# A change to a kernel

A Trainium2 kernel in Tile. Each change is traced through the code before it is run; then its result is given, and at the end why.

## The inputs

From the reference program:

~~~python
D_MODEL = 1024
BATCH = 1
SEQ = 2048
DEPTH = 1
CHUNK = 64
D_MIX = D_MODEL
D_LRU = D_MIX // 2
D_ATTN = D_MIX - D_LRU
HEAD_DIM = 64
N_ATTN_HEADS = D_ATTN // HEAD_DIM
LRU_BLOCKS = 8
LRU_BLOCK_W = D_LRU // LRU_BLOCKS
CONV_W = 4
LRU_C = 8.0
Q_BLOCK = 128
N_IN = 2 * D_LRU + 4 * D_ATTN + N_ATTN_HEADS
DEEPNORM_ALPHA = (2.0 * DEPTH) ** 0.25
DEEPNORM_BETA = (8.0 * DEPTH) ** -0.25
LN_EPS = 1e-5
NEG_INF = -1e30
kernel_name = "hymba_rglru_fox_adaln_deepnorm"
_first_inputs = setup_inputs
_narrow_inputs = setup_inputs
~~~

The reference program's inputs, by name, type and shape:

~~~text
x: float32 [1, 2048, 1024]
c: float32 [1, 1024]
w_ada: float32 [1, 1024, 3072]
b_ada: float32 [1, 3072]
w_in: float32 [1, 1024, 3080]
b_fgate: float32 [1, 8]
conv_w: float32 [1, 4, 512]
conv_b: float32 [1, 512]
w_gate_a: float32 [1, 8, 64, 64]
b_gate_a: float32 [1, 512]
w_gate_x: float32 [1, 8, 64, 64]
b_gate_x: float32 [1, 512]
lru_lambda: float32 [1, 512]
norm_lru: float32 [1, 512]
norm_attn: float32 [1, 512]
w_out: float32 [1, 1024, 1024]
ln_gain: float32 [1, 1024]
ln_bias: float32 [1, 1024]
~~~

## The kernel

This version passes the check below. Parts that the changes do not touch are left out, as marked.

~~~python
import math
from contextlib import ExitStack
import concourse.bass as bass
import concourse.tile as tile
from concourse import mybir
from concourse.bass_isa import ReduceOp
from concourse.masks import make_identity
from concourse._compat import with_exitstack
F16 = mybir.dt.float16
F32 = mybir.dt.float32
F32R = mybir.dt.float32r
AF = mybir.ActivationFunctionType
ALU = mybir.AluOpType
AX = mybir.AxisListType
PSUM = bass.MemoryType.PSUM
DRAM = bass.MemoryType.DRAM
P = 128
S = 2048
D = 1024
C = 512
H = 8
DH = 64
KT = D // P
TT = S // P
NC = 4
CH = 512
EPS = 1e-5
ALPHA = 2.0 ** 0.25
TINY = 1e-30
RS = 2.0 ** 10
LN64 = 6.0 * math.log(2.0)
@with_exitstack
def hybrid_mixer(
# ... lines 34 to 37 left out
    w_ada: bass.AP,
    b_ada: bass.AP,
    w_in: bass.AP,
    b_fgate: bass.AP,
# ... lines 42 to 49 left out
    norm_attn: bass.AP,
    w_out: bass.AP,
    ln_gain: bass.AP,
    ln_bias: bass.AP,
    out: bass.AP,
    dbg=None,
):
# ... lines 57 to 59 left out
    w_ada = w_ada[0]
    w_in = w_in[0]
    w_out = w_out[0]
    con = ctx.enter_context(tc.tile_pool(name="con", bufs=1))
    sb = ctx.enter_context(tc.tile_pool(name="sb", bufs=1))
    dr = ctx.enter_context(tc.tile_pool(name="dr", bufs=1, space=DRAM))
    def cst(shape, name, dt=F32):
        return con.tile(shape, dt, name=name, tag=name)
    def big(shape, dt, name):
        return sb.tile(shape, dt, name=name, tag="S", bufs=5)
    def r4(shape, name, dt=F32):
        return sb.tile(shape, dt, name=name, tag="r4", bufs=7)
    def t2(shape, name, dt=F32):
        return sb.tile(shape, dt, name=name, tag="t2", bufs=10)
    def sm(shape, name, dt=F32):
        return sb.tile(shape, dt, name=name, tag="sm", bufs=32)
    def mm(o, l, r, st, sp, chk=False):
        nc.tensor.matmul(o, lhsT=l, rhs=r, start=st, stop=sp, skip_group_check=chk)
    kd = dr.tile([H, P, S], F16, name="kd", tag="kd")
    kb = dr.tile([H, 68, S], F16, name="kb", tag="kb")
    vd = dr.tile([S, C], F32, name="vd", tag="vd")
    yf = dr.tile([4, P, S], F32, name="yf", tag="yf")
    qd = dr.tile([H, P, S], F16, name="qd", tag="qd")
    zd = dr.tile([S, C], F32, name="zd", tag="zd")
    yd = dr.tile([4, P, 2, S], F16, name="yd", tag="yd")
    wod = dr.tile([KT, P, 2, D], F16, name="wod", tag="wod")
    ident = cst([P, P], "ident")
    make_identity(nc, ident)
    ident16 = cst([P, P], "ident16", F16)
    nc.vector.tensor_copy(ident16, ident)
    identb = cst([P, P], "identb", F16)
    nc.vector.tensor_scalar(identb, ident, 32768.0, None, ALU.mult)
    ones = cst([P, P], "ones")
    nc.vector.memset(ones, 1.0)
    scr = r4([P, P], "scr")
    nc.vector.memset(scr, 0.0)
    nc.gpsimd.affine_select(out=scr, in_=scr, compare_op=ALU.is_ge, fill=-60000.0, base=0,
                            pattern=[[-1, P]], channel_multiplier=1)
    maskn = cst([P, P], "maskn", F16)
    nc.vector.tensor_copy(maskn, scr)
    tri = cst([P, P], "tri")
    nc.gpsimd.affine_select(out=tri, in_=ones, compare_op=ALU.is_ge, fill=0.0, base=0,
                            pattern=[[1, P]], channel_multiplier=-1)
    epsc = cst([P, 1], "epsc")
# ... lines 104 to 106 left out
    NV = 72
    vrow = r4([NV, P], "vrow")
    parts = [(c, 8), (b_ada, 24), (conv_w, 16), (conv_b, 4), (b_gate_a, 4), (b_gate_x, 4),
             (lru_lambda, 4), (norm_lru, 4), (norm_attn, 4)]
    o = 0
    for ap, n in parts:
        flat = ap[0] if len(ap.shape) == 2 else ap[0].rearrange("k n -> (k n)")
        nc.scalar.dma_start(vrow[o:o + n, :], flat.rearrange("(a b) -> a b", b=P))
        o += n
    bfg = cst([P, H], "bfg")
    nc.scalar.dma_start(bfg, b_fgate.partition_broadcast(P) if len(b_fgate.shape) == 1 else b_fgate[0].partition_broadcast(P))
    def all_max(col):
        r = sm([P, 1], "am")
        nc.gpsimd.partition_all_reduce(r, col, channels=P, reduce_op=ReduceOp.max)
        return r
    def absmax_of(src, axis=AX.X):
        col = sm([P, 1], "amc")
        nc.vector.tensor_reduce(out=col, in_=src, axis=axis, op=ALU.max, apply_absolute_value=True)
        r = all_max(col)
        g = sm([P, 1], "amg")
        nc.vector.tensor_scalar(g, r, TINY, None, ALU.max)
        return g
    hT_ctx = ExitStack()
    ps1 = ExitStack()
    pj = ps1.enter_context(tc.tile_pool(name="pj", bufs=4, space=PSUM))
    pg = ps1.enter_context(tc.tile_pool(name="pg", bufs=2, space=PSUM))
    pt = ps1.enter_context(tc.tile_pool(name="pt", bufs=2, space=PSUM))
    vcol = cst([P, NV], "vcol")
    pv = pt.tile([P, CH], F32, name="pv", tag="pt")
# ... lines 136 to 140 left out
    g_col = vcol[:, 64:72]
    cact = cst([P, KT], "cact")
    nc.scalar.activation(cact, c_col, AF.Silu)
    w_ada_v = w_ada.rearrange("(k p) n -> k p n", p=P)
    def ada_acc(col0, name):
        acc = r4([P, D], name)
        for k in range(KT):
            w = r4([P, D], "wada")
            nc.sync.dma_start(w, w_ada_v[k, :, col0:col0 + D])
            if k == 0:
                nc.vector.tensor_scalar(acc, w, cact[:, 0:1], None, ALU.mult)
            else:
                nc.vector.scalar_tensor_tensor(acc, w, cact[:, k:k + 1], acc, ALU.mult, ALU.add)
        return acc
    def ada_cols(acc):
        ps = pt.tile([P, CH], F32, name="pada", tag="pt")
        for m in range(KT):
            mm(ps[:, m:m + 1], acc[:, m * P:(m + 1) * P], ones[:, 0:1], m == 0, m == KT - 1, True)
        return ps
    def ln_stats(halves, eps):
        st = sm([P, 2, 6], "bst")
# ... lines 162 to 164 left out
        nc.vector.bn_aggr(mv, st)
        ve = sm([P, 1], "ve")
        nc.vector.tensor_scalar(ve, mv[:, 1:2], eps, None, ALU.add)
        rs = sm([P, 1], "rs")
        nc.gpsimd.tensor_tensor(out=rs, in0=ve, in1=mhalf[:, 0:1], op=ALU.pow)
        nm = sm([P, 1], "nm")
        nc.vector.scalar_tensor_tensor(nm, mv[:, 0:1], -1.0, rs, ALU.mult, ALU.mult)
        return rs, nm
    def load_x(ci):
        xs = []
        for i in range(4):
            t = ci * 4 + i
            hv = [t2([P, CH], f"xt{g}") for g in range(2)]
            for g in range(2):
                nc.sync.dma_start(hv[g], x[t * P:(t + 1) * P, g * CH:(g + 1) * CH])
            xs.append(hv)
        return xs
    def norm_x(xs):
        for hv in xs:
            rs, nm = ln_stats(hv, EPS)
            for g in range(2):
                nc.gpsimd.tensor_scalar(hv[g], hv[g], rs, nm, ALU.mult, ALU.add)
    a_scale = ada_acc(D, "acc_scale")
    Acol = cst([P, KT], "Acol")
    ps = ada_cols(a_scale)
    nc.vector.scalar_tensor_tensor(Acol, ps[:, 0:KT], 1.0, bada_col[:, 8:16], ALU.add, ALU.add)
    xs = load_x(0)
    norm_x(xs)
    a_shift = ada_acc(0, "acc_shift")
    Bcol = cst([P, KT], "Bcol")
    ps = ada_cols(a_shift)
    nc.vector.tensor_tensor(Bcol, ps[:, 0:KT], bada_col[:, 0:8], ALU.add)
    ma = sm([P, 1], "ma")
    nc.vector.tensor_reduce(out=ma, in_=Acol, axis=AX.X, op=ALU.max, apply_absolute_value=True)
    mb = sm([P, 1], "mb")
    nc.vector.tensor_reduce(out=mb, in_=Bcol, axis=AX.X, op=ALU.max, apply_absolute_value=True)
    bd = sm([P, 1], "bd")
    nc.vector.scalar_tensor_tensor(bd, ma, 32.0, mb, ALU.mult, ALU.add)
    bda = all_max(bd)
    ish = cst([P, 1], "ish")
    nc.vector.tensor_scalar(ish, bda, TINY, 2.0 ** -14, ALU.max, ALU.mult)
    sh = cst([P, 1], "sh")
    nc.vector.reciprocal(sh, ish)
    nc.vector.tensor_scalar(Acol, Acol, sh, None, ALU.mult)
    nc.vector.tensor_scalar(Bcol, Bcol, sh, None, ALU.mult)
    hT = [sb.tile([P, 2, S], F16, name=f"hT{k}", tag="H", bufs=8) for k in range(KT)]
    def make_h(ci, xs):
        sl = slice(ci * CH, (ci + 1) * CH)
        for k in range(KT):
            ps = pt.tile([P, CH], F32, name="ptr", tag="pt")
            ks = slice((k % 4) * P, (k % 4 + 1) * P)
            for i in range(4):
                nc.tensor.transpose(ps[:, i * P:(i + 1) * P], xs[i][k // 4][:, ks], ident)
            hf = sb.tile([P, CH], F32, name="hf", tag="xr", bufs=5)
            nc.scalar.activation(hf, ps, AF.Identity, scale=Acol[:, k:k + 1], bias=Bcol[:, k:k + 1])
            nc.vector.tensor_copy(hT[k][:, 0, sl], hf)
            nc.vector.tensor_tensor(hT[k][:, 1, sl], hf, hT[k][:, 0, sl], ALU.subtract)
    def norm_scalars(am, top, name):
        sc = con.tile([P, 2], F32, name=name, tag=name)
        nc.vector.tensor_scalar(sc[:, 1:2], am, 1.0 / top, None, ALU.mult)
        nc.vector.reciprocal(sc[:, 0:1], sc[:, 1:2])
        return sc
    w_in_v = w_in.rearrange("(k p) n -> p k n", p=P)
    def wh(shape, name):
        return sb.tile(shape, F16, name=name, tag="wh", bufs=6)
    def load_T(col0, name):
        raw = r4([P, KT, P], "wraw")
        nc.sync.dma_start(raw, w_in_v[:, :, col0:col0 + P])
        am = absmax_of(raw, AX.XY)
        sc = norm_scalars(am, RS, f"sc_{name}")
        u = cst([P, 1], f"u_{name}")
        nc.vector.tensor_tensor(u, sc[:, 1:2], ish, ALU.mult)
        w = wh([P, 2, KT, P], "wT")
        nc.scalar.activation(w[:, 0], raw, AF.Copy, scale=sc[:, 0:1])
        nc.vector.scalar_tensor_tensor(w[:, 1], raw, sc[:, 0:1], w[:, 0], ALU.mult, ALU.subtract)
        return w, u
    def load_N(col0, name):
        raws, cols = [], sm([P, 4], "amn")
        for q in range(4):
            raw = r4([P, 2, CH], "wraw")
            nc.sync.dma_start(raw, w_in_v[:, 2 * q:2 * q + 2, col0:col0 + CH])
            nc.vector.tensor_reduce(out=cols[:, q:q + 1], in_=raw, axis=AX.XY, op=ALU.max,
                                    apply_absolute_value=True)
            raws.append(raw)
        am = absmax_of(cols)
        sc = norm_scalars(am, RS, f"sc_{name}")
        u = cst([P, 1], f"u_{name}")
        nc.vector.tensor_tensor(u, sc[:, 1:2], ish, ALU.mult)
        ws = []
        for q in range(4):
            w = wh([P, 2, 2, CH], "wN")
            nc.scalar.activation(w[:, 0], raws[q], AF.Copy, scale=sc[:, 0:1])
            nc.vector.scalar_tensor_tensor(w[:, 1], raws[q], sc[:, 0:1], w[:, 0], ALU.mult, ALU.subtract)
            ws.append(w)
        return ws, u
    def proj_T(w, chunks):
        pss = [pj.tile([P, CH], F32, name="pp", tag="pj") for _ in chunks]
        for k in range(KT):
            for hl in range(2):
                for (ps, ci) in zip(pss, chunks):
                    mm(ps, w[:, 0, k, :], hT[k][:, hl, ci * CH:(ci + 1) * CH], k == 0 and hl == 0, False)
            for (ps, ci) in zip(pss, chunks):
                mm(ps, w[:, 1, k, :], hT[k][:, 0, ci * CH:(ci + 1) * CH], False, k == KT - 1)
        return pss
    def proj_N(ws, tt, extra=None):
        ps = pj.tile([P, CH], F32, name="pn", tag="pj")
        ts = slice(tt * P, (tt + 1) * P)
        for k in range(KT):
            w = ws[k // 2]
            mm(ps, hT[k][:, 0, ts], w[:, 0, k % 2, :], k == 0, False)
            mm(ps, hT[k][:, 0, ts], w[:, 1, k % 2, :], False, False)
            if extra is not None:
                extra(k, 0, tt)
            mm(ps, hT[k][:, 1, ts], w[:, 0, k % 2, :], False, k == KT - 1)
            if extra is not None:
                extra(k, 1, tt)
        return ps
    def log1p_exp(dst, z, n):
        a = t2([P, n], "la")
        nc.vector.scalar_tensor_tensor(a, z, -1.0, z, ALU.mult, ALU.max)
        e = t2([P, n], "le")
        nc.scalar.activation(e, a, AF.Exp, scale=-1.0)
# ... lines 287 to 306 left out
    def load_gates():
        for nm, ap in (("a", w_gate_a), ("x", w_gate_x)):
            raw = t2([P, 4, P], "graw")
            nc.vector.memset(raw, 0.0)
            for e in range(2):
                nc.sync.dma_start(raw[e * DH:(e + 1) * DH, :, e * DH:(e + 1) * DH],
                                  ap[0].rearrange("(j e) a b -> e a j b", e=2)[e])
            hl = r4([P, 2, 4, P], f"gw{nm}", F32R)
            hi, lo = hl[:, 0], hl[:, 1]
            nc.scalar.copy(hi, raw)
            nc.vector.tensor_tensor(lo, raw, hi, ALU.subtract)
            gw[nm] = (hi, lo)
    XL = [big([P, S + 3], F32, f"XL{j}") for j in range(4)]
# ... lines 320 to 322 left out
    def lru_conv(ci, j):
        X = XL[j]
        b0 = ci * CH
        xc = t2([P, CH], "xc")
        nc.scalar.activation(xc, X[:, b0 + 3:b0 + CH + 3], AF.Identity, scale=cwus[j][:, 3:4], bias=cb_col[:, j:j + 1])
        for k in range(3):
            nc.vector.scalar_tensor_tensor(xc, X[:, b0 + k:b0 + k + CH], cwus[j][:, k:k + 1], xc, ALU.mult, ALU.add)
        xh = t2([P, CH], "xh", F32R)
        nc.scalar.copy(xh, xc)
        xl = t2([P, CH], "xl", F32R)
        nc.gpsimd.tensor_tensor(out=xl, in0=xc, in1=xh, op=ALU.subtract)
        return xc, xh, xl
    def lru_gates(ci, j, xc, xh, xl):
        res = []
        for nm, bc in (("a", ba_col), ("x", bx_col)):
            g = pg.tile([P, CH], F32, name="pgate", tag="pg")
# ... lines 339 to 349 left out
        sl = slice(ci * CH, (ci + 1) * CH)
        a = t2([P, CH], "aa")
        nc.scalar.activation(a, r, AF.Exp, scale=L8n[:, j:j + 1])
        nc.scalar.activation(r, r, AF.Tanh, scale=L8p[:, j:j + 1])
# ... lines 354 to 362 left out
    def lru_sumsq(ci):
        sl = slice(ci * CH, (ci + 1) * CH)
        ss = t2([P, CH], "ss")
        nc.gpsimd.tensor_tensor(out=ss, in0=XL[0][:, sl], in1=XL[0][:, sl], op=ALU.mult)
        for j in range(1, 4):
            s2 = t2([P, CH], "s2")
            nc.gpsimd.tensor_tensor(out=s2, in0=XL[j][:, sl], in1=XL[j][:, sl], op=ALU.mult)
            nc.gpsimd.tensor_tensor(out=ss, in0=ss, in1=s2, op=ALU.add)
        return ss
    def lru_norm(ci, ss):
        sl = slice(ci * CH, (ci + 1) * CH)
        ps = pt.tile([P, CH], F32, name="pss", tag="pt")
        mm(ps, ones, ss, True, True)
        rb = t2([P, CH], "rb")
        nc.scalar.activation(rb, ps, AF.Sqrt, scale=1.0 / C, bias=epsc)
        nc.vector.reciprocal(rb, rb)
        for j in range(4):
            nc.vector.tensor_tensor(XL[j][:, sl], XL[j][:, sl], rb, ALU.mult)
    def lru_gen():
        last = None
        for ci in range(NC):
            for jp in range(2):
                js = (2 * jp, 2 * jp + 1)
                cv = [lru_conv(ci, j) for j in js]
                yield
                gt = [lru_gates(ci, j, *cv[e]) for e, j in enumerate(js)]
                for e, j in enumerate(js):
                    lru_back(ci, j, *gt[e])
                if last is not None and jp == 0:
                    lru_norm(*last)
            last = (ci, lru_sumsq(ci))
        yield
        lru_norm(*last)
        yield
    wu = [load_T(j * P, f"xr{j}") for j in range(4)]
    cwus = []
    for j in range(4):
        cwu = cst([P, 4], f"cwu{j}")
        nc.vector.tensor_scalar(cwu, cw_col[:, :, j], wu[j][1], None, ALU.mult)
        cwus.append(cwu)
    def xr_chunk(ci):
        for j in range(4):
            ps = proj_T(wu[j][0], [ci])[0]
            nc.scalar.copy(XL[j][:, 3 + ci * CH:3 + (ci + 1) * CH], ps)
    make_h(0, xs)
    for ci in range(1, NC):
# ... lines 409 to 413 left out
    load_gates()
    crow = t2([2, D], "crow", F16)
    nc.gpsimd.memset(crow, RS)
    for h in range(H):
        for q in range(2):
            nc.gpsimd.dma_start(kb[h, DH:DH + 2, q * D:(q + 1) * D], crow)
    QB = [cst([68, CH], f"qb{i}", F16) for i in range(3)]
    Z = [cst([P, 4, 68], f"Z{i}", F16) for i in range(2)]
    for q in QB:
        nc.gpsimd.dma_start(q[66:68, :], crow[:, 0:CH])
    for z in Z:
        nc.gpsimd.memset(z, 0.0)
    bg = lru_gen()
    k_sc = []
    def qk_group(col0, kind, p, hook=None):
        w, u = load_T(col0 + p * P, f"{kind}{p}")
        st = big([P, S], F32, f"{kind}st")
        for half in range(2):
            pss = proj_T(w, [2 * half, 2 * half + 1])
            for q in range(2):
                ci = 2 * half + q
                nc.scalar.copy(st[:, ci * CH:(ci + 1) * CH], pss[q])
            if hook is not None:
                hook()
        if kind == "k":
            am = absmax_of(st)
            sc = norm_scalars(am, 4.0, f"sck{p}")
            f = cst([P, 1], f"fk{p}")
            nc.vector.tensor_tensor(f, u, sc[:, 1:2], ALU.mult)
            k_sc.append(f)
            s = sc[:, 0:1]
            dsts = [(kd, 1, 0), (kb, None, 0)]
        else:
            s = cst([P, 1], f"fq{p}")
            nc.vector.tensor_tensor(s, u, k_sc[p], ALU.mult)
            dsts = [(qd, 0, 1)]
        for half in range(2):
            hl = wh([P, 2, D], f"{kind}hl")
            sl = slice(half * D, (half + 1) * D)
            nc.scalar.activation(hl[:, 0], st[:, sl], AF.Copy, scale=s)
            nc.vector.scalar_tensor_tensor(hl[:, 1], st[:, sl], s, hl[:, 0], ALU.mult, ALU.subtract)
            for e in range(2):
                es = slice(e * DH, (e + 1) * DH)
                for dst, lo_i, hi_i in dsts:
                    nc.sync.dma_start(dst[2 * p + e, hi_i * DH:(hi_i + 1) * DH, sl], hl[es, 0])
                    if lo_i is not None:
                        nc.sync.dma_start(dst[2 * p + e, lo_i * DH:(lo_i + 1) * DH, sl], hl[es, 1])
    next(bg, None)
    for p in range(4):
        qk_group(3 * C, "k", p, lambda: next(bg, None))
    for _ in bg:
        pass
    a_gate = ada_acc(2 * D, "acc_gate")
    gbc = r4([P, D], "gbc")
    nc.sync.dma_start(gbc, b_ada[0, 2 * D:3 * D].partition_broadcast(P))
    for n in range(2):
        sl = slice(n * CH, (n + 1) * CH)
        ps = pt.tile([P, CH], F32, name="pgt", tag="pt")
        mm(ps, ones, a_gate[:, sl], True, True)
        nc.vector.tensor_tensor(gbc[:, sl], ps, gbc[:, sl], ALU.add)
    w_out_v = w_out.rearrange("(k p) n -> k p n", p=P)
    wocol = sm([P, KT], "wocol")
    for k in range(KT):
        raw = r4([P, D], "woraw")
        nc.sync.dma_start(raw, w_out_v[k])
        nc.vector.tensor_reduce(out=wocol[:, k:k + 1], in_=raw, axis=AX.X, op=ALU.max, apply_absolute_value=True)
    am_w = absmax_of(wocol)
    am_g = absmax_of(g_col)
    am_t = absmax_of(gbc)
    nc.vector.tensor_tensor(am_w, am_w, am_g, ALU.mult)
    nc.vector.tensor_tensor(am_w, am_w, am_t, ALU.mult)
    nc.vector.tensor_scalar(am_w, am_w, TINY, None, ALU.max)
    sc_o = norm_scalars(am_w, RS, "sc_o")
    so = sm([P, 1], "so")
    nc.vector.tensor_scalar(so, sc_o[:, 0:1], 1.0 / ALPHA, None, ALU.mult)
    nc.vector.tensor_scalar(gbc, gbc, so, None, ALU.mult)
    for k in range(KT):
        raw = r4([P, D], "woraw")
        nc.sync.dma_start(raw, w_out_v[k])
        nc.vector.scalar_tensor_tensor(raw, raw, g_col[:, k:k + 1], gbc, ALU.mult, ALU.mult)
        w = wh([P, 2, D], "wo_p")
        nc.scalar.copy(w[:, 0], raw)
        nc.vector.tensor_tensor(w[:, 1], raw, w[:, 0], ALU.subtract)
        nc.sync.dma_start(wod[k], w)
    zcol = cst([P, 32], "zcol")
    for j in range(4):
        w, u = load_T(C + j * P, f"zr{j}")
        for half in range(2):
            pss = proj_T(w, [2 * half, 2 * half + 1])
            for q in range(2):
                ci = 2 * half + q
                sl = slice(ci * CH, (ci + 1) * CH)
                sz = t2([P, CH], "szr")
                nc.scalar.activation(sz, pss[q], AF.Silu, scale=u)
                nc.vector.tensor_reduce(out=zcol[:, 4 * j + ci:4 * j + ci + 1], in_=sz, axis=AX.X, op=ALU.max,
                                        apply_absolute_value=True)
                nc.vector.tensor_tensor(XL[j][:, sl], XL[j][:, sl], sz, ALU.mult)
        nc.sync.dma_start(yf[j], XL[j][:, 0:S])
    raw = t2([P, KT, H], "wfraw")
    nc.sync.dma_start(raw, w_in_v[:, :, 6 * C:6 * C + H])
    am = absmax_of(raw, AX.XY)
    sc_f = norm_scalars(am, RS, "sc_f")
    u_f = cst([P, 1], "u_f")
    nc.vector.tensor_tensor(u_f, sc_f[:, 1:2], ish, ALU.mult)
    wf = cst([P, KT, 2 * H], "wf", F16)
    nc.scalar.activation(wf[:, :, 0:H], raw, AF.Copy, scale=sc_f[:, 0:1])
    nc.vector.scalar_tensor_tensor(wf[:, :, H:2 * H], raw, sc_f[:, 0:1], wf[:, :, 0:H], ALU.mult, ALU.subtract)
    pf = pt.tile([P, TT, 2 * H], F32, name="pf", tag="pt")
    def fl_mm(k, hl, tt):
        ts = slice(tt * P, (tt + 1) * P)
        n = 2 * H if hl == 0 else H
        mm(pf[:, tt, 0:n], hT[k][:, hl, ts], wf[:, k, 0:n], tt == 0 and k == 0 and hl == 0,
           tt == TT - 1 and k == KT - 1 and hl == 1, True)
    wz, uz = load_N(5 * C, "za")
    for tt in range(TT):
        ps = proj_N(wz, tt, fl_mm)
        sz = t2([P, CH], "sza")
        nc.scalar.activation(sz, ps, AF.Silu, scale=uz)
        nc.vector.tensor_reduce(out=zcol[:, 16 + tt:17 + tt], in_=sz, axis=AX.X, op=ALU.max,
                                apply_absolute_value=True)
        nc.sync.dma_start(zd[tt * P:(tt + 1) * P, :], sz)
    am_z = absmax_of(zcol)
    sc_y = norm_scalars(am_z, 2.0 ** 13 / math.sqrt(float(C)), "sc_y")
    kap = cst([P, 1], "kap")
    nc.vector.tensor_tensor(kap, sc_y[:, 1:2], sc_o[:, 1:2], ALU.mult)
    for j in range(4):
        yst = big([P, S], F32, "yst")
        nc.sync.dma_start(yst, yf[j])
        for half in range(2):
            sl = slice(half * D, (half + 1) * D)
            hl = wh([P, 2, D], "yhl")
            nc.scalar.activation(hl[:, 0], yst[:, sl], AF.Copy, scale=sc_y[:, 0:1])
            nc.vector.scalar_tensor_tensor(hl[:, 1], yst[:, sl], sc_y[:, 0:1], hl[:, 0], ALU.mult, ALU.subtract)
            nc.sync.dma_start(yd[j, :, :, sl], hl)
    Wc = cst([P, H, TT], "Wc")
    Tc = cst([P, H, TT], "Tc")
    bias = cst([P, NC, H, TT], "bias")
    ndc = cst([P, NC, H], "ndc")
    ndr = cst([P, 2, P], "ndr", F16)
    def decay_gen():
        fls = t2([P, TT, H], "fls")
        nc.vector.tensor_copy(fls, pf[:, :, 0:H])
        nc.vector.tensor_tensor(fls, fls, pf[:, :, H:2 * H], ALU.add)
        nc.vector.scalar_tensor_tensor(fls, fls, u_f, bfg.unsqueeze(1).broadcast_to([P, TT, H]), ALU.mult, ALU.add)
        lf = t2([P, TT * H], "lf")
        fl2 = fls.rearrange("p t h -> p (t h)")
        log1p_exp(lf, fl2, TT * H)
        lfT = t2([P, H, TT], "lfT")
        nc.vector.scalar_tensor_tensor(lfT, fls.rearrange("p t h -> p h t"), 0.0, lf.rearrange("p (t h) -> p h t", h=H),
                                       ALU.min, ALU.subtract)
        yield
        ps = pt.tile([P, CH], F32, name="pcs", tag="pt")
        lf2 = lfT.rearrange("p h t -> p (h t)")
        mm(ps[:, 0:P], tri, lf2, True, True)
        nc.vector.tensor_copy(Wc, ps[:, 0:P].rearrange("p (h t) -> p h t", t=TT))
        ps = pt.tile([P, CH], F32, name="pct", tag="pt")
        mm(ps[:, 0:P], ones, lf2, True, True)
        nc.vector.tensor_copy(Tc, ps[:, 0:P].rearrange("p (h t) -> p h t", t=TT))
        R = t2([P, NC, H, TT], "R")
        nc.vector.memset(R, 0.0)
        for ci in range(NC):
            top = TT if ci == 0 else 4 * ci + 4
            for kt in range(4 * ci, top - 1):
                nc.vector.tensor_tensor(R[:, ci, :, kt + 1:kt + 2], R[:, ci, :, kt:kt + 1], Tc[:, :, kt:kt + 1], ALU.subtract)
            for kt in range(4 * ci - 1, -1, -1):
                nc.vector.tensor_tensor(R[:, ci, :, kt:kt + 1], R[:, ci, :, kt + 1:kt + 2], Tc[:, :, kt:kt + 1], ALU.add)
            nc.vector.scalar_tensor_tensor(bias[:, ci], R[:, ci], LN64, Wc, ALU.add, ALU.subtract)
        nc.vector.tensor_scalar(ndc, R[:, 0].rearrange("p h (c i) -> p c h i", i=4)[:, :, :, 0], 8.0 / RS, None, ALU.mult)
        nd = t2([P, H, TT], "nd")
        nc.vector.tensor_tensor(nd, R[:, 0], Wc, ALU.subtract)
        yield
        ps = pt.tile([P, CH], F32, name="pnd", tag="pt")
        nc.tensor.transpose(ps[:, 0:P], nd.rearrange("p h t -> p (h t)"), ident)
        ndf = t2([P, P], "ndf")
        nc.vector.tensor_scalar(ndf, ps[:, 0:P], 8.0 / RS, None, ALU.mult)
        nc.vector.tensor_copy(ndr[:, 0], ndf)
        nc.vector.tensor_tensor(ndr[:, 1], ndf, ndr[:, 0], ALU.subtract)
        for h in range(H):
            for a in range(2):
                nc.sync.dma_start(kb[h, DH + 2 + a, :].rearrange("(t p) -> t p", p=P), ndr[h * TT:(h + 1) * TT, a, :])
        yield
    dg = decay_gen()
    next(dg)
    wv, uv = load_N(4 * C, "v")
    vcolm = sm([P, TT], "vcolm")
    for tt in range(TT):
        ps = proj_N(wv, tt)
        dst = t2([P, CH], "vst")
        nc.scalar.copy(dst, ps)
        nc.sync.dma_start(vd[tt * P:(tt + 1) * P, :], dst)
        if tt in (3, 8):
            next(dg)
        nc.vector.tensor_reduce(out=vcolm[:, tt:tt + 1], in_=dst, axis=AX.X, op=ALU.max, apply_absolute_value=True)
    am = absmax_of(vcolm)
    sc_v = norm_scalars(am, RS, "sc_v")
    vs = cst([P, 2], "vs")
    nc.vector.tensor_tensor(vs[:, 0:1], uv, sc_v[:, 1:2], ALU.mult)
    nc.vector.scalar_tensor_tensor(vs[:, 1:2], vs[:, 0:1], 1.0 / C, vs[:, 0:1], ALU.mult, ALU.mult)
    ys = cst([P, 1], "ys")
    nc.vector.tensor_tensor(ys, vs[:, 0:1], sc_y[:, 0:1], ALU.mult)
    V = []
    for g in range(4):
        v = big([P, 4, H, 130], F16, "V16")
        vst = big([P, 4, CH], F32, "vst4")
        nc.sync.dma_start(vst, vd[g * CH:(g + 1) * CH, :].rearrange("(t p) n -> p t n", p=P))
        src = vst.rearrange("p t (h d) -> p t h d", d=DH)
        nc.vector.memset(v[:, :, :, DH:DH + 1], 1.0)
        for t in range(4):
            nc.scalar.activation(v[:, t, :, 0:DH], src[:, t], AF.Copy, scale=sc_v[:, 0:1])
            nc.vector.scalar_tensor_tensor(v[:, t, :, DH + 1:2 * DH + 1], src[:, t], sc_v[:, 0:1],
                                           v[:, t, :, 0:DH], ALU.mult, ALU.subtract)
        V.append(v)
    for p in range(4):
        qk_group(2 * C, "q", p)
    ps1.close()
    ps2 = ctx.enter_context(ExitStack())
    pacc = ps2.enter_context(tc.tile_pool(name="pacc", bufs=3, space=PSUM))
    po = ps2.enter_context(tc.tile_pool(name="po", bufs=1, space=PSUM))
    pm = ps2.enter_context(tc.tile_pool(name="pm", bufs=2, space=PSUM))
    pst = ps2.enter_context(tc.tile_pool(name="pst", bufs=2, space=PSUM))
    lng = r4([P, D], "lng")
    nc.sync.dma_start(lng, ln_gain[0].partition_broadcast(P))
    lnb = r4([P, D], "lnb")
    nc.sync.dma_start(lnb, ln_bias[0].partition_broadcast(P))
    wo = []
    for k in range(KT):
        if k < 6:
            w = wh([P, 2, D], "wo")
        elif k == 6:
            wlast = big([P, 2, 2, D], F16, "wol")
            w = wlast[:, 0]
        else:
            w = wlast[:, 1]
        nc.sync.dma_start(w, wod[k])
        wo.append(w)
    cnt = [0]
    def maxpass(ci, h):
        n = cnt[0]
        cnt[0] += 1
        qb, z = QB[n % 3], Z[n % 2]
        sl = slice(ci * CH, (ci + 1) * CH)
        nk = (ci + 1) * CH
        kk = sb.tile([P, 2, S], F16, name="kk", tag="H", bufs=8)
        nc.sync.dma_start(kk[:, 0, 0:nk], kd[h, :, 0:nk])
        nc.sync.dma_start(kk[0:68, 1, 0:nk], kb[h, :, 0:nk])
        nc.sync.dma_start(qb[0:DH, :], qd[h, DH:P, sl])
        qs = sb.tile([P, CH], F16, name="qs", tag="qs", bufs=3)
        nc.sync.dma_start(qs, qd[h, :, sl])
        nc.gpsimd.memset(qb[DH:DH + 2, :], 0.0)
        mc = sm([P, 4, 4], "mc")
        for i in range(4):
            nk = (4 * ci + i + 1) * P
            for b in range(ci + 1):
                w = min(CH, nk - b * CH)
                ps = pm.tile([P, CH], F32, name="pmx", tag="pm")
                last = b == ci
                mm(ps[:, 0:w], qb[:, i * P:(i + 1) * P], kk[0:68, 1, b * CH:b * CH + w], True, not last)
                if last:
                    mm(ps[:, w - P:w], identb, maskn, False, True)
                nc.vector.tensor_reduce(out=mc[:, i, b:b + 1], in_=ps[:, 0:w], axis=AX.X, op=ALU.max)
        if ci > 0:
            m = sm([P, 4], "mrow")
            nc.vector.tensor_reduce(out=m, in_=mc[:, :, 0:ci + 1], axis=AX.X, op=ALU.max)
        else:
            m = mc[:, :, 0]
        t = sm([P, 4], "trow")
        nc.vector.tensor_scalar(t, m, -1.0 / RS, ndc[:, ci, h:h + 1], ALU.mult, ALU.add)
        nc.vector.tensor_copy(z[:, :, DH], t)
        nc.vector.tensor_tensor(z[:, :, DH + 1], t, z[:, :, DH], ALU.subtract)
        ps = pm.tile([P, CH], F32, name="pzt", tag="pm")
        for i in range(4):
            mm(ps[0:DH + 2, i * P:(i + 1) * P], z[:, i, 0:DH + 2], ident16, i == 0, i == 3, True)
        nc.scalar.copy(qb[DH:DH + 2, :], ps[DH:DH + 2, :])
        return kk, qb, qs
    def s_t(ci, h, kt, kk, qb, qs):
        q0 = max(0, kt - 4 * ci) * P
        w = CH - q0
        ks = slice(kt * P, (kt + 1) * P)
        ps = pst.tile([P, CH], F32, name="pst", tag="pst")
        mm(ps[:, 0:w], kk[:, 0, ks], qs[:, q0:CH], True, False)
        mm(ps[:, 0:w], kk[0:DH + 2, 1, ks], qb[0:DH + 2, q0:CH], False, True)
        pf32 = t2([P, CH], "pf32")
        nc.scalar.activation(pf32[:, 0:w], ps[:, 0:w], AF.Exp, scale=DH ** -0.5, bias=bias[:, ci, h, kt:kt + 1])
        if kt >= 4 * ci:
            nc.gpsimd.affine_select(out=pf32[:, 0:P], in_=pf32[:, 0:P], compare_op=ALU.is_ge, fill=0.0, base=0,
                                    pattern=[[1, P]], channel_multiplier=-1)
        ph = sb.tile([P, 2, CH], F16, name="ph", tag="xr", bufs=5)
# ... lines 701 to 703 left out
    def av(ci, h, kt, ph, acc):
        i0 = max(0, kt - 4 * ci)
        vt = V[kt // 4][:, kt % 4, h, :]
        for i in range(i0, 4):
            o = acc[i // 2][:, (i % 2) * 256:(i % 2) * 256 + 129]
            ms = slice((i - i0) * P, (i - i0 + 1) * P)
            mm(o, ph[:, 0, ms], vt[:, 0:129], kt == 0 and i % 2 == 0, False, True)
            mm(o[:, 0:65], ph[:, 1, ms], vt[:, 0:65], False, kt == 4 * ci + i and i % 2 == 1, True)
    def fin(ci, h, acc, Y):
        for g in range(2):
            a = acc[g].rearrange("p (i n) -> p i n", n=256)
            rv = sm([P, 2, 1], "rv")
            nc.vector.reciprocal(rv, a[:, :, DH:DH + 1])
            tmp = sb.tile([P, 2, DH], F32, name="ytmp", tag="ytmp", bufs=3)
            nc.vector.tensor_copy(tmp, a[:, :, 0:DH])
            nc.vector.tensor_tensor(tmp, tmp, a[:, :, DH + 1:2 * DH + 1], ALU.add)
            nc.vector.tensor_tensor(Y[:, 2 * g:2 * g + 2, h * DH:(h + 1) * DH], tmp, rv.broadcast_to([P, 2, DH]),
                                    ALU.mult)
    def out_gen(ci, Y):
        tail = ci == NC - 1
        yr = sb.tile([P, 4, 2, CH], F16, name="yr", tag="H", bufs=8)
# ... lines 725 to 736 left out
        def prep(i):
# ... lines 738 to 743 left out
            ps = po.tile([P, CH], F32, name="pyt", tag="po")
# ... lines 745 to 752 left out
        for i in range(4):
# ... lines 754 to 758 left out
            for n in range(2):
                ns = slice(n * CH, (n + 1) * CH)
                if tail:
                    pq = pacc.tile([P, CH], F32, name="pout", tag="acc")
                else:
                    pq = po.tile([P, CH], F32, name="pout", tag="po")
# ... lines 765 to 782 left out
    LOOK = 3
    SIDE = 37.0
    Y = {}
# ... lines 786 to 788 left out
    def drain(n):
        while len(pend) > n:
            ci, h, kt, ph, acc = pend.pop(0)
            av(ci, h, kt, ph, acc)
            if kt == 4 * ci + 3:
                fin(ci, h, acc, Y[ci])
                if h == H - 1:
                    side.append(out_gen(ci, Y[ci]))
    def pump(n):
        for _ in range(n):
            while side:
                try:
                    next(side[0])
                    break
                except StopIteration:
                    side.pop(0)
    credit = 0.0
    for n, (ci, h) in enumerate(items):
        kk, qb, qs = nxt
        if n + 1 < len(items):
            nxt = maxpass(*items[n + 1])
        if h == 0:
            Y[ci] = sb.tile([P, 4, CH], F32, name="Y", tag="H", bufs=8)
        acc = [pacc.tile([P, CH], F32, name="acc", tag="acc") for _ in range(2)]
# ... lines 813 to 822 left out
_INS = ["x", "c", "w_ada", "b_ada", "w_in", "b_fgate", "conv_w", "conv_b", "w_gate_a", "b_gate_a",
        "w_gate_x", "b_gate_x", "lru_lambda", "norm_lru", "norm_attn", "w_out", "ln_gain", "ln_bias"]
_OUTS = [((1, 2048, 1024), "float32")]
def kernel(**inputs):
# ... lines 827 to 833 left out
    for name in _INS:
        a = _np.ascontiguousarray(inputs[name])
        arrays[f"in_{name}_dram"] = a
        args.append(nc.dram_tensor(f"in_{name}_dram", a.shape, _mybir.dt.from_np(a.dtype), kind="ExternalInput").ap())
    for i, (shape, dtype) in enumerate(_OUTS):
        dt = _mybir.dt.from_np(_np.dtype(dtype))
        args.append(nc.dram_tensor(f"out_{i}_dram", shape, dt, kind="ExternalOutput").ap())
# ... lines 841 to 845 left out
~~~

## The check

Each version is built for the chip and then run in the instruction-level simulator with its race detector on. The run must end, and the outputs must be finite and agree with the reference within bounds. A version can fail by a data race, a semaphore race, a deadlock, NaN or inf, wrong values, a read of memory that it has not written, or a refusal by the build. The simulator fills memory that was never written with NaN and refuses most reads of bytes that still belong to an earlier tile. Tile gives a tile its slot at its first write; tiles of one tag take their slots in the order in which the code first writes them, while other ready work may be reordered; a deadlock over slots is found when the kernel is built.

## Change 1, to the kernel above

~~~diff
--- before.py
+++ after.py
@@ -66,9 +66,9 @@
     def cst(shape, name, dt=F32):
         return con.tile(shape, dt, name=name, tag=name)
     def big(shape, dt, name):
-        return sb.tile(shape, dt, name=name, tag="S", bufs=5)
+        return sb.tile(shape, dt, name=name, tag="S", bufs=4)
     def r4(shape, name, dt=F32):
-        return sb.tile(shape, dt, name=name, tag="r4", bufs=7)
+        return sb.tile(shape, dt, name=name, tag="r4", bufs=9)
     def t2(shape, name, dt=F32):
         return sb.tile(shape, dt, name=name, tag="t2", bufs=10)
     def sm(shape, name, dt=F32):
@@ -219,8 +219,9 @@
             nc.scalar.activation(hf, ps, AF.Identity, scale=Acol[:, k:k + 1], bias=Bcol[:, k:k + 1])
             nc.vector.tensor_copy(hT[k][:, 0, sl], hf)
             nc.vector.tensor_tensor(hT[k][:, 1, sl], hf, hT[k][:, 0, sl], ALU.subtract)
-    def norm_scalars(am, top, name):
-        sc = con.tile([P, 2], F32, name=name, tag=name)
+    def norm_scalars(am, top, name, sc=None):
+        if sc is None:
+            sc = con.tile([P, 2], F32, name=name, tag=name)
         nc.vector.tensor_scalar(sc[:, 1:2], am, 1.0 / top, None, ALU.mult)
         nc.vector.reciprocal(sc[:, 0:1], sc[:, 1:2])
         return sc
@@ -424,77 +425,125 @@
     for z in Z:
         nc.gpsimd.memset(z, 0.0)
     bg = lru_gen()
+    def split_out(hi, lo, src, sc):
+        nc.scalar.activation(hi, src, AF.Copy, scale=sc)
+        nc.vector.scalar_tensor_tensor(lo, src, sc, hi, ALU.mult, ALU.subtract)
+    def qk_store(dsts, p, hl, sl):
+        for e in range(2):
+            es = slice(e * DH, (e + 1) * DH)
+            for dst, lo_i, hi_i in dsts:
+                nc.sync.dma_start(dst[2 * p + e, hi_i * DH:(hi_i + 1) * DH, sl], hl[es, 0])
+                if lo_i is not None:
+                    nc.sync.dma_start(dst[2 * p + e, lo_i * DH:(lo_i + 1) * DH, sl], hl[es, 1])
     k_sc = []
-    def qk_group(col0, kind, p, hook=None):
-        w, u = load_T(col0 + p * P, f"{kind}{p}")
-        st = big([P, S], F32, f"{kind}st")
+    def k_group(p, hook):
+        w, u = load_T(3 * C + p * P, f"k{p}")
+        sts = [r4([P, 2, CH], "kst") for _ in range(2)]
+        cols = sm([P, 2], "kcol")
         for half in range(2):
             pss = proj_T(w, [2 * half, 2 * half + 1])
             for q in range(2):
-                ci = 2 * half + q
-                nc.scalar.copy(st[:, ci * CH:(ci + 1) * CH], pss[q])
-            if hook is not None:
-                hook()
-        if kind == "k":
-            am = absmax_of(st)
-            sc = norm_scalars(am, 4.0, f"sck{p}")
-            f = cst([P, 1], f"fk{p}")
-            nc.vector.tensor_tensor(f, u, sc[:, 1:2], ALU.mult)
-            k_sc.append(f)
-            s = sc[:, 0:1]
-            dsts = [(kd, 1, 0), (kb, None, 0)]
-        else:
-            s = cst([P, 1], f"fq{p}")
-            nc.vector.tensor_tensor(s, u, k_sc[p], ALU.mult)
-            dsts = [(qd, 0, 1)]
+                nc.scalar.copy(sts[half][:, q, :], pss[q])
+            nc.vector.tensor_reduce(out=cols[:, half:half + 1], in_=sts[half], axis=AX.XY, op=ALU.max,
+                                    apply_absolute_value=True)
+            hook()
+        am = absmax_of(cols)
+        sc = norm_scalars(am, 4.0, f"sck{p}")
+        f = cst([P, 1], f"fk{p}")
+        nc.vector.tensor_tensor(f, u, sc[:, 1:2], ALU.mult)
+        k_sc.append(f)
         for half in range(2):
-            hl = wh([P, 2, D], f"{kind}hl")
-            sl = slice(half * D, (half + 1) * D)
-            nc.scalar.activation(hl[:, 0], st[:, sl], AF.Copy, scale=s)
-            nc.vector.scalar_tensor_tensor(hl[:, 1], st[:, sl], s, hl[:, 0], ALU.mult, ALU.subtract)
-            for e in range(2):
-                es = slice(e * DH, (e + 1) * DH)
-                for dst, lo_i, hi_i in dsts:
-                    nc.sync.dma_start(dst[2 * p + e, hi_i * DH:(hi_i + 1) * DH, sl], hl[es, 0])
-                    if lo_i is not None:
-                        nc.sync.dma_start(dst[2 * p + e, lo_i * DH:(lo_i + 1) * DH, sl], hl[es, 1])
+            hl = wh([P, 2, D], "khl")
+            split_out(hl[:, 0], hl[:, 1], sts[half].rearrange("p a b -> p (a b)"), sc[:, 0:1])
+            qk_store([(kd, 1, 0), (kb, None, 0)], p, hl, slice(half * D, (half + 1) * D))
+    def q_group(p, hook):
+        w, u = load_T(2 * C + p * P, f"q{p}")
+        s = cst([P, 1], f"fq{p}")
+        nc.vector.tensor_tensor(s, u, k_sc[p], ALU.mult)
+        for half in range(2):
+            pss = proj_T(w, [2 * half, 2 * half + 1])
+            hl = wh([P, 2, D], "qhl")
+            for q in range(2):
+                qs = slice(q * CH, (q + 1) * CH)
+                split_out(hl[:, 0, qs], hl[:, 1, qs], pss[q], s)
+            qk_store([(qd, 0, 1)], p, hl, slice(half * D, (half + 1) * D))
+            hook()
+    def wout_gen():
+        a_gate = ada_acc(2 * D, "acc_gate")
+        gbc = r4([P, D], "gbc")
+        nc.sync.dma_start(gbc, b_ada[0, 2 * D:3 * D].partition_broadcast(P))
+        for n in range(2):
+            if n == 0:
+                yield
+            sl = slice(n * CH, (n + 1) * CH)
+            ps = pt.tile([P, CH], F32, name="pgt", tag="pt")
+            mm(ps, ones, a_gate[:, sl], True, True)
+            nc.vector.tensor_tensor(gbc[:, sl], ps, gbc[:, sl], ALU.add)
+        w_out_v = w_out.rearrange("(k p) n -> k p n", p=P)
+        wocol = sm([P, KT], "wocol")
+        for k in range(KT):
+            raw = r4([P, D], "woraw")
+            nc.sync.dma_start(raw, w_out_v[k])
+            nc.vector.tensor_reduce(out=wocol[:, k:k + 1], in_=raw, axis=AX.X, op=ALU.max, apply_absolute_value=True)
+            if k % 2 == 1:
+                yield
+        am_w = absmax_of(wocol)
+        am_g = absmax_of(g_col)
+        am_t = absmax_of(gbc)
+        nc.vector.tensor_tensor(am_w, am_w, am_g, ALU.mult)
+        nc.vector.tensor_tensor(am_w, am_w, am_t, ALU.mult)
+        nc.vector.tensor_scalar(am_w, am_w, TINY, None, ALU.max)
+        norm_scalars(am_w, RS, None, sc_o)
+        so = sm([P, 1], "so")
+        nc.vector.tensor_scalar(so, sc_o[:, 0:1], 1.0 / ALPHA, None, ALU.mult)
+        nc.vector.tensor_scalar(gbc, gbc, so, None, ALU.mult)
+        for k in range(KT):
+            raw = r4([P, D], "woraw")
+            nc.sync.dma_start(raw, w_out_v[k])
+            nc.vector.scalar_tensor_tensor(raw, raw, g_col[:, k:k + 1], gbc, ALU.mult, ALU.mult)
+            w = wh([P, 2, D], "wo_p")
+            nc.scalar.copy(w[:, 0], raw)
+            nc.vector.tensor_tensor(w[:, 1], raw, w[:, 0], ALU.subtract)
+            nc.sync.dma_start(wod[k], w)
+            yield
+    sc_o = cst([P, 2], "sc_o")
     next(bg, None)
     for p in range(4):
-        qk_group(3 * C, "k", p, lambda: next(bg, None))
+        k_group(p, lambda: next(bg, None))
+    wv, uv = load_N(4 * C, "v")
+    vcolm = sm([P, TT], "vcolm")
+    for tt in range(TT):
+        ps = proj_N(wv, tt)
+        dst = t2([P, CH], "vst")
+        nc.scalar.copy(dst, ps)
+        nc.sync.dma_start(vd[tt * P:(tt + 1) * P, :], dst)
+        if tt % 2 == 1:
+            next(bg, None)
+        nc.vector.tensor_reduce(out=vcolm[:, tt:tt + 1], in_=dst, axis=AX.X, op=ALU.max, apply_absolute_value=True)
+    am = absmax_of(vcolm)
+    sc_v = norm_scalars(am, RS, "sc_v")
+    vs = cst([P, 2], "vs")
+    nc.vector.tensor_tensor(vs[:, 0:1], uv, sc_v[:, 1:2], ALU.mult)
+    nc.vector.scalar_tensor_tensor(vs[:, 1:2], vs[:, 0:1], 1.0 / C, vs[:, 0:1], ALU.mult, ALU.mult)
     for _ in bg:
         pass
-    a_gate = ada_acc(2 * D, "acc_gate")
-    gbc = r4([P, D], "gbc")
-    nc.sync.dma_start(gbc, b_ada[0, 2 * D:3 * D].partition_broadcast(P))
-    for n in range(2):
-        sl = slice(n * CH, (n + 1) * CH)
-        ps = pt.tile([P, CH], F32, name="pgt", tag="pt")
-        mm(ps, ones, a_gate[:, sl], True, True)
-        nc.vector.tensor_tensor(gbc[:, sl], ps, gbc[:, sl], ALU.add)
-    w_out_v = w_out.rearrange("(k p) n -> k p n", p=P)
-    wocol = sm([P, KT], "wocol")
-    for k in range(KT):
-        raw = r4([P, D], "woraw")
-        nc.sync.dma_start(raw, w_out_v[k])
-        nc.vector.tensor_reduce(out=wocol[:, k:k + 1], in_=raw, axis=AX.X, op=ALU.max, apply_absolute_value=True)
-    am_w = absmax_of(wocol)
-    am_g = absmax_of(g_col)
-    am_t = absmax_of(gbc)
-    nc.vector.tensor_tensor(am_w, am_w, am_g, ALU.mult)
-    nc.vector.tensor_tensor(am_w, am_w, am_t, ALU.mult)
-    nc.vector.tensor_scalar(am_w, am_w, TINY, None, ALU.max)
-    sc_o = norm_scalars(am_w, RS, "sc_o")
-    so = sm([P, 1], "so")
-    nc.vector.tensor_scalar(so, sc_o[:, 0:1], 1.0 / ALPHA, None, ALU.mult)
-    nc.vector.tensor_scalar(gbc, gbc, so, None, ALU.mult)
-    for k in range(KT):
-        raw = r4([P, D], "woraw")
-        nc.sync.dma_start(raw, w_out_v[k])
-        nc.vector.scalar_tensor_tensor(raw, raw, g_col[:, k:k + 1], gbc, ALU.mult, ALU.mult)
-        w = wh([P, 2, D], "wo_p")
-        nc.scalar.copy(w[:, 0], raw)
-        nc.vector.tensor_tensor(w[:, 1], raw, w[:, 0], ALU.subtract)
-        nc.sync.dma_start(wod[k], w)
+    V = []
+    def v_gen():
+        for g in range(4):
+            v = big([P, 4, H, 130], F16, "V16")
+            nc.vector.memset(v[:, :, :, DH:DH + 1], 1.0)
+            for half in range(2):
+                vst = r4([P, 2, CH], "vst4")
+                r0 = (4 * g + 2 * half) * P
+                nc.sync.dma_start(vst, vd[r0:r0 + 2 * P, :].rearrange("(t p) n -> p t n", p=P))
+                src = vst.rearrange("p t (h d) -> p t h d", d=DH)
+                for t in range(2):
+                    o = v[:, 2 * half + t]
+                    split_out(o[:, :, 0:DH], o[:, :, DH + 1:2 * DH + 1], src[:, t], sc_v[:, 0:1])
+            V.append(v)
+            yield
+    wg = wout_gen()
+    vg = v_gen()
     zcol = cst([P, 32], "zcol")
     for j in range(4):
         w, u = load_T(C + j * P, f"zr{j}")
@@ -508,6 +557,7 @@
                 nc.vector.tensor_reduce(out=zcol[:, 4 * j + ci:4 * j + ci + 1], in_=sz, axis=AX.X, op=ALU.max,
                                         apply_absolute_value=True)
                 nc.vector.tensor_tensor(XL[j][:, sl], XL[j][:, sl], sz, ALU.mult)
+            next(wg, None)
         nc.sync.dma_start(yf[j], XL[j][:, 0:S])
     raw = t2([P, KT, H], "wfraw")
     nc.sync.dma_start(raw, w_in_v[:, :, 6 * C:6 * C + H])
@@ -532,19 +582,30 @@
         nc.vector.tensor_reduce(out=zcol[:, 16 + tt:17 + tt], in_=sz, axis=AX.X, op=ALU.max,
                                 apply_absolute_value=True)
         nc.sync.dma_start(zd[tt * P:(tt + 1) * P, :], sz)
+        if tt % 2 == 1:
+            next(wg, None)
+        if tt % 4 == 3:
+            next(vg, None)
+    for _ in wg:
+        pass
+    for _ in vg:
+        pass
+    def ysplit_gen():
+        for j in range(4):
+            for half in range(2):
+                sl = slice(half * D, (half + 1) * D)
+                yst = r4([P, D], "yst")
+                nc.sync.dma_start(yst, yf[j, :, sl])
+                hl = wh([P, 2, D], "yhl")
+                split_out(hl[:, 0], hl[:, 1], yst, sc_y[:, 0:1])
+                nc.sync.dma_start(yd[j, :, :, sl], hl)
+            yield
     am_z = absmax_of(zcol)
     sc_y = norm_scalars(am_z, 2.0 ** 13 / math.sqrt(float(C)), "sc_y")
     kap = cst([P, 1], "kap")
     nc.vector.tensor_tensor(kap, sc_y[:, 1:2], sc_o[:, 1:2], ALU.mult)
-    for j in range(4):
-        yst = big([P, S], F32, "yst")
-        nc.sync.dma_start(yst, yf[j])
-        for half in range(2):
-            sl = slice(half * D, (half + 1) * D)
-            hl = wh([P, 2, D], "yhl")
-            nc.scalar.activation(hl[:, 0], yst[:, sl], AF.Copy, scale=sc_y[:, 0:1])
-            nc.vector.scalar_tensor_tensor(hl[:, 1], yst[:, sl], sc_y[:, 0:1], hl[:, 0], ALU.mult, ALU.subtract)
-            nc.sync.dma_start(yd[j, :, :, sl], hl)
+    ys = cst([P, 1], "ys")
+    nc.vector.tensor_tensor(ys, vs[:, 0:1], sc_y[:, 0:1], ALU.mult)
     Wc = cst([P, H, TT], "Wc")
     Tc = cst([P, H, TT], "Tc")
     bias = cst([P, NC, H, TT], "bias")
@@ -593,38 +654,12 @@
                 nc.sync.dma_start(kb[h, DH + 2 + a, :].rearrange("(t p) -> t p", p=P), ndr[h * TT:(h + 1) * TT, a, :])
         yield
     dg = decay_gen()
-    next(dg)
-    wv, uv = load_N(4 * C, "v")
-    vcolm = sm([P, TT], "vcolm")
-    for tt in range(TT):
-        ps = proj_N(wv, tt)
-        dst = t2([P, CH], "vst")
-        nc.scalar.copy(dst, ps)
-        nc.sync.dma_start(vd[tt * P:(tt + 1) * P, :], dst)
-        if tt in (3, 8):
-            next(dg)
-        nc.vector.tensor_reduce(out=vcolm[:, tt:tt + 1], in_=dst, axis=AX.X, op=ALU.max, apply_absolute_value=True)
-    am = absmax_of(vcolm)
-    sc_v = norm_scalars(am, RS, "sc_v")
-    vs = cst([P, 2], "vs")
-    nc.vector.tensor_tensor(vs[:, 0:1], uv, sc_v[:, 1:2], ALU.mult)
-    nc.vector.scalar_tensor_tensor(vs[:, 1:2], vs[:, 0:1], 1.0 / C, vs[:, 0:1], ALU.mult, ALU.mult)
-    ys = cst([P, 1], "ys")
-    nc.vector.tensor_tensor(ys, vs[:, 0:1], sc_y[:, 0:1], ALU.mult)
-    V = []
-    for g in range(4):
-        v = big([P, 4, H, 130], F16, "V16")
-        vst = big([P, 4, CH], F32, "vst4")
-        nc.sync.dma_start(vst, vd[g * CH:(g + 1) * CH, :].rearrange("(t p) n -> p t n", p=P))
-        src = vst.rearrange("p t (h d) -> p t h d", d=DH)
-        nc.vector.memset(v[:, :, :, DH:DH + 1], 1.0)
-        for t in range(4):
-            nc.scalar.activation(v[:, t, :, 0:DH], src[:, t], AF.Copy, scale=sc_v[:, 0:1])
-            nc.vector.scalar_tensor_tensor(v[:, t, :, DH + 1:2 * DH + 1], src[:, t], sc_v[:, 0:1],
-                                           v[:, t, :, 0:DH], ALU.mult, ALU.subtract)
-        V.append(v)
+    yg = ysplit_gen()
+    def q_hook():
+        next(dg, None)
+        next(yg, None)
     for p in range(4):
-        qk_group(2 * C, "q", p)
+        q_group(p, q_hook)
     ps1.close()
     ps2 = ctx.enter_context(ExitStack())
     pacc = ps2.enter_context(tc.tile_pool(name="pacc", bufs=3, space=PSUM))
@@ -640,7 +675,7 @@
         if k < 6:
             w = wh([P, 2, D], "wo")
         elif k == 6:
-            wlast = big([P, 2, 2, D], F16, "wol")
+            wlast = sb.tile([P, 2, 2, D], F16, name="wol", tag="H", bufs=8)
             w = wlast[:, 0]
         else:
             w = wlast[:, 1]
~~~

### Trace

1. The diff in order.
- `big` (tag S) goes from 5 to 4 buffers; `r4` goes from 7 to 9.
- `norm_scalars` can take an existing `sc` tile.
- `split_out` and `qk_store` are new. `qk_group` becomes `k_group` (two `r4` tiles `kst`, one `sm` tile `kcol`) and `q_group` (splits straight from PSUM).
- The w_out preparation becomes `wout_gen`; `sc_o` becomes a `cst`.
- The V projection moves before the zr loop, with `next(bg, None)` inside it. `v_gen` builds V16 from `r4` halves.
- zr and za loops pump `wg` and `vg`; the yd split becomes `ysplit_gen`; `ys` moves.
- `decay_gen` and `ysplit_gen` are driven by `q_hook`.
- `wlast` moves from tag S to tag H.

2. Space. The S slot is sized by V16, 4·8·130·2 = 8320 bytes, against 8204 for XL. One slot fewer removes 8320. Two `r4` slots at 4096 add 8192. Every new `r4` tile (`kst`, `vst4`, `yst`) is 1024 fp32, so 4096 bytes. `wol` is 2·2·1024·2 = 8192 bytes, equal to hT at 2·2048·2. The constant pool keeps the same names and sizes. The total falls by 128 bytes.

3. Tag S: can four slots carry XL and V16? XL[0..3] hold all four. The last access to each is `nc.sync.dma_start(yf[j], XL[j][:, 0:S])`, in the zr loop. The first V16 write comes from `next(vg, None)` at tt = 3 of the za loop, later in code. V16 then takes four slots at tt = 3, 7, 11 and 15. `yst`, `vst4`, `kst` and `wol` no longer use S, so no fifth tile exists and nothing waits on a later release.

4. The background LRU. `lru_gen` yields twice per ci (8), then once before the last `lru_norm` and once after it: 10. `next(bg, None)` runs once, then eight times in `k_group`: nine in all, stopping before the last `lru_norm`. The V loop calls it first at tt = 1, while `dst` (t2) still awaits its `tensor_reduce`. Does that hold too many t2 slots? The resumed section is only `lru_norm(*last)`: live are `ss`, `dst` and `rb`, 3 of 10. The heavier gate sections ran inside `k_group`, which holds no t2 tile, so their hidden lines meet no new pressure. `for _ in bg` finishes before zr multiplies XL.

5. Tag r4 with 9 slots. The two `gw` tiles stay live to the end of the gates. In `k_group`: `wraw` 1, `kst` 2, `gw` 2, so 5. V `load_N`: four raws plus at most 2 `gw`, so 6. The zr loop: `a_gate`, `gbc`, one `wada` or `woraw`, one `wraw`. The za load: four raws plus `gbc` and the current `woraw`. `gbc` outlives more than nine later tiles, but slots come from a free pool, so a long-lived tile occupies one slot and blocks no rotation.

6. Tag wh with 6 slots, each 4096 bytes. The za loop has `wz` at 4 plus one `wo_p`, released by its DMA to `wod`: 5. `q_group` has one `wT`, one `qhl`, then `yhl` in the hook. The V loop has four `wN`, and `lru_norm` takes none. These fit in code order.

7. PSUM tag pt has 2 buffers. `pf` is first written by `fl_mm` at tt = 0 and is now held until `decay_gen` first runs in `q_hook`. Who else asks for pt meanwhile? `pgt` is written in `wout_gen` on its second `next`, during zr j = 0, before `pf`. `v_gen` and the rest of `wout_gen` use none. `decay_gen` reads `pf` into `fls` in its first section, before `pcs`. Two slots suffice. `pf` keeps its own bank, so its single start at tt = 0 is undisturbed by the interleaved work.

8. Are the generators drained in time? `wout_gen` yields 1 + 4 + 8 = 13. Zr gives 8 nexts and za up to 8, and `for _ in wg` closes the rest, before `kap` reads `sc_o[:, 1:2]`. `sc_o = cst(...)` precedes the first `next(wg)`, and `norm_scalars(am_w, RS, None, sc_o)` writes both columns. `decay_gen` needs 3 nexts and `ysplit_gen` 4 plus one to finish. `q_hook` runs 8 times, so `kb` rows, `bias`, `ndc` and every `yd[j]` are written in code before the attention loop. `sc_y` is bound before `yg` first runs, `vs` before `ys`, and `u_f` before `dg`.

9. Operands in `q_group`. `nc.vector.scalar_tensor_tensor(lo, src, sc, hi, ...)` has `src` in PSUM and `hi` in SBUF. The Trainium skill's PSUM page allows one PSUM tensor input on VectorE, and this has exactly one. Output is fp16 in SBUF, so the 4-byte PSUM write rule does not apply. ScalarE and VectorE both read `pss[q]`; could they collide in the bank? The activation writes `hi`, which the VectorE instruction reads, so the reads are ordered. Tile also serializes same-bank pairs of two engines within a tile, as here on `pss[q]`. The two q halves fill columns 0:1024 of `hl` before `qk_store`.

10. Values. `k_group` takes the absolute maximum of each half over XY, then `absmax_of(cols)`; the maximum is the same as over the whole. `kst` flattens [2, 512] to 1024 contiguous columns matching `half * D`. `v_gen` uses r0 = (4g + 2·half)·128 and writes v[:, 2·half + t]. For g = 3, half = 1 this is rows 1792 to 2047, tiles 2 and 3. `yf[j, :, sl]` matches `yd[j, :, :, sl]`. DRAM tiles carry tracked dependencies, so `vd` and `yf` reads follow their writes.

11. Tag H loses one slot permanently to `wol`. Its first write follows the last hT read by `proj_T`, so it waits only on earlier work. Visible users afterwards: `kk` for two heads, `Y` for the current and previous ci, one `yr`. With `wol` that is 6 of 8. `out_gen` is partly left out, so any further H tiles there cannot be counted; two more would still fit. Whether hidden lines use `w_out_v` or `gbc`, now local, is also not visible; the visible attention code uses `wo`, read from `wod`.

12. Weighing. No fault is certain on the printed lines. The riskiest new access is `wol` in tag H, closed on visible lines by the count of 6 out of 8; next is `pf` held across the za loop, closed by the `pgt` write preceding it. The remaining doubt is the unseen part of `out_gen`. The forecast is a pass, with a slot deadlock as the likeliest alternative.

Verdict before the run: it passes the check (chance of passing: 86 in 100).

### Result

The version passed the check.

## Why change 1 passed

A near version deadlocked:

~~~text
DeadlockException: Deadlock detected!
Tile wol_5316 (needed by I-5317, InstDMACopy from kernel.py::682) is waiting for a slot of tag 'S' of pool 'sb' (bufs=4); all of that tag's slots are held by V16_3948, V16_4156, V16_4357, V16_4551.
Tile xres_9351 (needed by I-9352, InstDMACopy from kernel.py::777) is waiting for a slot of tag 'r4' of pool 'sb' (bufs=9); all of that tag's slots are held by lnb_5302, lng_5300, xres_6345, xres_6375, xres_6785, xres_7196, xres_8178, xres_8224, xres_8787.
Tile pout_6594 (needed by I-6595, InstMatmult from kernel.py::77) is waiting for a slot of tag 'po' of pool 'po' (bufs=1); all of that tag's slots are held by pout_6467.
[cut]
~~~

From that version to this one:

~~~diff
--- before.py
+++ after.py
@@ -676,5 +676,5 @@
             w = wh([P, 2, D], "wo")
         elif k == 6:
-            wlast = big([P, 2, 2, D], F16, "wol")
+            wlast = sb.tile([P, 2, 2, D], F16, name="wol", tag="H", bufs=8)
             w = wlast[:, 0]
         else:
~~~

The weakest place is `wlast`, the tile for `wo[6]` and `wo[7]`. Tag S now has 4 buffers, and `v_gen` fills them with four V16 tiles, one per `g`. Every V16 stays live through attention, because `av` reads `V[kt // 4]` up to the last `ci`. A fifth S tile would therefore need a slot that opens only after attention.

The line `wlast = sb.tile([P, 2, 2, D], F16, name="wol", tag="H", bufs=8)` avoids that. Tag H's eight hT tiles have their last readers in the projections, `q_group` being the last, all before `wol` in code. Both shapes take 8192 bytes, and the printed H users afterwards come to 6 of 8 slots with `wol` included.

The near version kept `big(...)`. Its message says exactly this: `wol_5316` waits for tag 'S', held by V16_3948, V16_4156, V16_4357 and V16_4551. The waits of `xres_9351` and `pout_6594` are likely downstream: output work needs `wo` while attention cannot finish. The lines of `out_gen` that would show it are left out. The original kernel had `bufs=5`, room for four V16 and `wol`.

The rule comes from the code and the message: when all slots of a tag are held, a tile gets one only when a holder is released. The deadlock is found while building, so nothing would reach a chip.

The trace in hindsight. The forecast was right. Step 3 decided it, with step 11: four V16 fill tag S, "so no fifth tile exists", and `wol` sits in tag H. The recounts hold: 8320 − 8192 = 128 bytes saved, 10 yields against 9 early `next` calls, 13 yields in `wout_gen`, 6 of 8 H slots on printed lines. Step 11's H count and its remark on hidden users of `w_out_v` and `gbc` rested on the left-out `out_gen`; the pass settles, for the build and the simulator, that neither breaks.

To carry over. When a change lowers a tag's `bufs`, list every tile of that tag still live at each later first write, and check that a late tile such as `wol` has a slot outside those held to the end. When the tile moves to another tag, count that tag's live tiles too.
